# A change to a kernel

A Trainium2 kernel in raw Bass. Each change is traced through the code before it is run; then its result is given, and at the end why.

## The inputs

From the reference program:

~~~python
D_MODEL = 1024
BATCH = 1
SEQ = 512
DEPTH = 2
DEC_BATCH = 1
DEC_SEQ = 64
PAST_LEN = 256
CHUNK = 64
Q_BLOCK = 128
H_A = 8
HD_A = 64
W_A = H_A * HD_A
H_B = 8
HD_B = 64
W_B = H_B * HD_B
H_IDX = 8
D_IDX = 64
MAX_SELECT = 256
N_BUCKETS = 32
MAX_DISTANCE = 128
LN_EPS = 1e-5
ALPHA = (2 * DEPTH) ** 0.25
BETA = (8 * DEPTH) ** -0.25
SB_SCALE = HD_A ** -0.5
ATT_SCALE = HD_B ** -0.5
SPLIT_SIZES = (W_A, W_A, W_A, W_A, W_B, HD_B, HD_B, W_B, H_IDX * D_IDX, D_IDX, H_IDX, D_MODEL, D_MODEL)
D_IN = 4 * W_A + 2 * W_B + 2 * HD_B + H_IDX * D_IDX + D_IDX + H_IDX + 2 * D_MODEL
kernel_name = 'stickbreak_dsa_hybrid_stream_step'
_drawn_inputs = setup_inputs
def setup_inputs(seed: int = 0) -> dict:
    key = jax.random.key(seed)
    ks = jax.random.split(key, 18)
    nrm = jax.random.normal
    f32 = jnp.float32
    col_scale = jnp.concatenate([jnp.full((n,), s, f32) for n, s in zip(
        SPLIT_SIZES, (1.0, 1.0, BETA, 1.0, 1.0, 1.0, BETA, 1.0, 1.0, 1.0, 1.0, 1.0, 1.0))])
    return {
        'x_prompt': nrm(ks[0], (BATCH, SEQ, D_MODEL), f32),
        'x_sample': nrm(ks[1], (DEC_BATCH, DEC_SEQ, D_MODEL), f32),
        'cache_sb_k': nrm(ks[2], (DEPTH, DEC_BATCH, PAST_LEN, H_A, HD_A), f32),
        'cache_sb_v': BETA * nrm(ks[3], (DEPTH, DEC_BATCH, PAST_LEN, H_A, HD_A), f32),
        'cache_dsa_k': nrm(ks[4], (DEPTH, DEC_BATCH, PAST_LEN, HD_B), f32),
        'cache_dsa_v': BETA * nrm(ks[5], (DEPTH, DEC_BATCH, PAST_LEN, HD_B), f32),
        'cache_idx_k': nrm(ks[6], (DEPTH, DEC_BATCH, PAST_LEN, D_IDX), f32),
        'ln_in_g': 1.0 + 0.02 * nrm(ks[7], (D_MODEL,), f32),
        'ln_in_b': 0.02 * nrm(ks[8], (D_MODEL,), f32),
        'w_in': nrm(ks[9], (DEPTH, D_MODEL, D_IN), f32) * (D_MODEL ** -0.5) * col_scale,
        'b_in': 0.02 * nrm(ks[10], (DEPTH, D_IN), f32),
        'w_proj_a': nrm(ks[11], (DEPTH, W_A, D_MODEL), f32) * (W_A ** -0.5),
        'w_proj_b': nrm(ks[12], (DEPTH, W_B, D_MODEL), f32) * (W_B ** -0.5),
        'w_out': nrm(ks[13], (DEPTH, D_MODEL, D_MODEL), f32) * (D_MODEL ** -0.5) * BETA,
        'ln_g': 1.0 + 0.02 * nrm(ks[14], (DEPTH, D_MODEL), f32),
        'ln_b': 0.02 * nrm(ks[15], (DEPTH, D_MODEL), f32),
        'rel_bias': 0.2 * nrm(ks[16], (N_BUCKETS, H_B), f32),
    }
def setup_inputs(seed=0):
    import zlib
    import numpy as np
    out = dict(_drawn_inputs(seed))
    spreads = {}
    factors = {'cache_sb_k': 8.0,
     'cache_sb_v': 8.0,
     'cache_dsa_k': 5.506,
     'cache_dsa_v': 4.447,
     'cache_idx_k': 4.958,
     'ln_in_g': 2.79,
     'ln_in_b': 2.923,
     'w_proj_b': 3.886,
     'rel_bias': 8.0}
    for name, (base, spread) in spreads.items():
        noise = np.random.default_rng([zlib.crc32(name.encode()), seed]).standard_normal(out[name].shape)
        drawn = base * np.exp(spread * noise) if base else spread * noise
        out[name] = __import__('jax').numpy.asarray(drawn.astype(out[name].dtype))
    for name, factor in factors.items():
        out[name] = (out[name] * factor).astype(out[name].dtype)
    return out
~~~

## The kernel

This version passes the check below. Parts that the changes do not touch are left out, as marked.

~~~python
import numpy as np
import concourse.bass as bass
from concourse import mybir
from contextlib import ExitStack
D = 1024
DEPTH = 2
SEQ = 512
DEC = 64
PAST = 256
TOK = DEC + SEQ
KEYS = PAST + TOK
NH = 8
HD = 64
W = NH * HD
# ... lines 15 to 18 left out
SCALE = HD ** -0.5
N_BUCKETS = 32
MAX_DISTANCE = 128
K8 = D // 128
HALF = TOK // 2
PAIRS = NH // 2
# ... lines 25 to 40 left out
UNITS = ([("KI", 0)] + [("QI", m) for m in range(4)] + [("KV", 0)]
# ... lines 42 to 45 left out
U = {x: n for n, x in enumerate(UNITS)}
N_WO = U[("WO", 0)]
N_G = U[("GB", 0)]
# ... lines 49 to 68 left out
def act_evacs(u):
    return sum(1 for k, _ in UNITS[:u] if k != "PR")
BIAS_COL = {"QA": 0, "KA": 4, "VA": 8, "GA": 12, "QB": 16, "KV": 20, "GB": 21, "QI": 25, "KI": 29, "RA": 30, "RB": 38}
NBIAS = 46
TILES = [(0, DEC)] + [(DEC + 128 * i, 128) for i in range(4)]
PROMPT_I = [3, 2, 1]
IDX = [("p", i) for i in PROMPT_I] + [("s", 0)]
N_IDX = len(IDX)
BT_ORDER = IDX + [("p", 0)]
# ... lines 78 to 86 left out
    at = sum(128 * (j + 1) for j in range(i))
# ... lines 88 to 97 left out
A_UNITS = 8
# ... lines 99 to 101 left out
A_ROWS = ([(0, 512), (512, 512)], [(0, 384), (384, 128), (512, 384), (896, 128)],
          [(0, 256), (256, 256), (512, PAST + DEC)])
A_MASK_AT = (0, 128, 256)
S_HALF = (PAST + DEC) // 2
SS_KEYS = (128, 128, DEC)
def build(nc, A, outs):
# ... lines 108 to 111 left out
    scratch = nc.dram_tensor("rel_bias_rows", [128, NH, REL], f32, kind="Internal").ap()
    ctx = ExitStack()
    with ctx:
        def sb(name, shape, dt):
# ... lines 116 to 121 stand in the diff
        raw = [sb(f"raw{s}", [128, 2048], f32) for s in range(2)]
        w_hi = [sb(f"w_hi{s}", [128, 1024], f32r) for s in range(2)]
        w_lo = [sb(f"w_lo{s}", [128, 1024], f32r) for s in range(2)]
        qy = sb("qy", [128, 8, TOK], f32)
# ... lines 126 to 128 left out
        before = sb("before", [128, 640], bf16)
        before_s = sb("before_s", [128, PAST + DEC], bf16)
        bias_all = sb("bias_all", [128, DEPTH * NBIAS], f32)
        bias = sb("bias", [128, NBIAS], f32)
        bias_q = sb("bias_q", [128, 8], f32)
# ... lines 134 to 143 left out
        rstd = sb("rstd", [128, 5], f32)
        spare = sb("spare", [128, 1], f32)
        one_eps = sb("one_eps", [128, 3], f32)
        REGION = 19712
# ... lines 148 to 153 stand in the diff
        late_y_lo = sb("late_y_lo", [128, 8, TOK], f32r)
        late_m_hi = sb("late_m_hi", [128, 8, TOK], f32r)
        late_m_lo = sb("late_m_lo", [128, 8, TOK], f32r)
        sb("above_late", [128, REGION - 4 * 8 * TOK], f32)
        def view(at, *shape):
            n = int(np.prod(shape))
            assert at + n <= REGION, (at, n)
            v = attn[:, at:at + n]
            if len(shape) == 2:
                v = v.rearrange("p (a b) -> p a b", a=shape[0])
            if len(shape) == 3:
                v = v.rearrange("p (a b c) -> p a b c", a=shape[0], b=shape[1])
            return v
        o_qs, o_kt = PAIRS * SEQ, PAIRS * SEQ + PAIRS * 2 * DEC
        o_v = o_kt + PAIRS * KEYS
        o_x = o_v + 7 * W
        q_a = view(0, PAIRS, SEQ)
        q_s = view(o_qs, PAIRS, 2, DEC)
        past_a = view(0, 2, W)
        past_b = view(2 * W, 2, 128)
        past_i = view(2 * W + 256, 2, 128)
# ... lines 175 to 182 stand in the diff
        prob_T = view(o_x + 2 * KEYS + 3072, 4, 512)
        mask_bias = view(o_x + 2 * KEYS + 5120, 2, 512)
        gate = x_nat[:, :, :].rearrange("p a n -> p (a n)")[:, 0:8 * TOK].rearrange("p (m t) -> p m t", m=8)
        z_at = (o_x + 7808, o_x, o_x + 2688)
        z_slot = [view(at, 1024) for at in z_at]
        sp_slot = [view(at, 1024) for at in (o_x + 8832, o_x + 1664, o_x + 3712)]
        past_clamp = view(o_x + 6784, 1024)
        wt_slot = [view(at, 2, 512) for at in (o_x + 4736, o_x + 5760)]
        r0 = o_x + 4 * KEYS + N_SC + 2 * TOK
        rows = view(r0, NH, REL)
        const = view(r0 + NH * REL, 3, 128)
        onehot = view(r0 + NH * REL + 512, REL)
        bias_rows = view(r0 + NH * REL + 512 + REL, 128)
# ... lines 196 to 199 left out
        ps = ctx.enter_context(nc.psum_tensor("ps", [128, 8, 512], f32))
# ... lines 201 to 213 left out
        s_hi = sem("hi_ready")
        s_lo = sem("lo_ready")
# ... lines 216 to 224 left out
        s_pastT = sem("past_transposed")
        s_pastev = sem("past_evacuated")
        s_zero = sem("zeros_written")
# ... lines 228 to 234 stand in the diff
        s_relu = sem("relu_ready")
        s_acc = sem("score_accumulated")
        s_top = sem("top_step")
# ... lines 238 to 240 left out
        s_lg = sem("logits_done")
# ... lines 242 to 265 left out
        s_kept = sem("x_kept_in_dram")
# ... lines 267 to 291 left out
        def w_chunk(c, L):
            kind, n, _ = CHUNKS[c]
            slot = raw[c % 2]
# ... lines 295 to 309 left out
        def unit_views(u):
# ... lines 311 to 314 left out
            if kind == "WO":
                src = raw[c % 2][:, :].rearrange("p (k c) -> p k c", k=4)[:, 2 * at:2 * at + 2, :]
                j, q = divmod(u - N_WO, 4)
                dst = [(y[:, q, :] if j else x[u % 2][:, :]).rearrange("p (k c) -> p k c", k=2)
                       for x, y in ((w_hi, wo_hi), (w_lo, wo_lo))]
            else:
                cols = HD + NH if kind == "KI" else 128
                src = k8[:, :, 128 * at:128 * at + cols]
                dst = [x[u % 2][:, :].rearrange("p (k c) -> p k c", k=8)[:, :, 0:cols] for x in (w_hi, w_lo)]
# ... lines 324 to 328 left out
        def y_head(act, L, i):
# ... lines 330 to 332 left out
            nc.scalar.activation(late_y_hi[:, i, :], qy[:, y_row(i), :],
                                 mybir.ActivationFunctionType.Copy).then_inc(s_yhi, 1)
        @block.sync
        def _(sp):
            sp.dma_start(x_nat[0:DEC, 0, :], A["x_sample"][0]).then_inc(s_xin[0], 16)
            for t in range(1, 5):
                sp.dma_start(x_nat[:, t, :], A["x_prompt"][0, 128 * t - 128:128 * t]).then_inc(s_xin[t], 16)
            def weights(c, L):
                sp.wait_ge(s_lo, L * NU + 1 + (FIRST_UNIT[c - 1] if c >= 2 else 0))
                for dst, src in w_chunk(c, L):
                    sp.dma_start(dst, src).then_inc(s_arr[c % 2], 16)
# ... lines 344 to 355 left out
            for L in range(DEPTH):
                for c in range(NC):
# ... lines 358 to 366 left out
                    if c == 1:
                        sp.wait_ge(s_x0, L * 5 + 5)
                        sp.wait_ge(s_x, L * 5 + 5)
                        sp.dma_start(x_kept, x_nat[:, :, :].rearrange("p a n -> p (a n)")).then_inc(s_kept, 16)
                    if CHUNKS[c][0:2] == ("PR", 2):
                        sp.wait_ge(s_gate, L * 8 + 8)
                        sp.wait_ge(s_kept, L * 16 + 16)
# ... lines 374 to 381 left out
        def _(pe):
            mm = nc.tensor.matmul
# ... lines 384 to 396 left out
            def x_transpose(L, t):
                t0, n = TILES[t]
# ... lines 399 to 410 left out
            for L in range(DEPTH):
                def wait_evacuated(g):
                    if g >= 2:
                        u = max(n for n in range(N_WO) if GROUP[n] <= g - 2)
                        if UNITS[u][0] == "PR":
                            pe.wait_ge(s_mul, L * 16 + 2 * UNITS[u][1] + g - 2 - GROUP[u] + 1)
                        else:
                            pe.wait_ge(s_ev, L * (N_WO - 8) + act_evacs(u) + 1)
# ... lines 419 to 428 left out
                def dense(u):
                    kind, m = UNITS[u]
                    pe.wait_ge(s_lo, L * NU + u + 2)
                    _, hi, lo = unit_views(u)
# ... lines 433 to 443 left out
                def front(u, half):
# ... lines 445 to 451 left out
                    _, hi, lo = unit_views(u)
# ... lines 453 to 469 left out
                pe.wait_ge(s_ev, L * (N_WO - 8) + 1)
                for t in range(5):
                    t0 = TILES[t][0]
                    last = nc.tensor.transpose(ps[:, 4, 72 * t:72 * t + 72], tmp_T[0:72, 0, t0:t0 + 128],
# ... lines 474 to 478 left out
                for bank, src in ((4, past_i), (5, past_b)):
                    for r in range(2):
                        last = nc.tensor.transpose(ps[:, bank, 128 * r:128 * r + 128], src[:, r, :], ident)
                for m in range(PAIRS):
                    for r in range(2):
                        last = nc.tensor.transpose(ps[:, 6 + m // 2, 256 * (m % 2) + 128 * r:256 * (m % 2) + 128 * r + 128],
                                                   past_a[:, r, 128 * m:128 * m + 128], ident)
# ... lines 486 to 493 stand in the diff
                    ti, h = divmod(s, NH)
# ... lines 495 to 504 stand in the diff
                    wait_evacuated(g)
                    _, hi, lo = unit_views(u)
                    for half in range(2):
                        out = ps[:, 2 * (g % 2) + half, 0:HALF]
                        cols = slice(HALF * half, HALF * half + HALF)
                        for k in range(8):
                            if k % 2 == 0:
                                index_scores(s + 8 * half + k)
                            for i, (a, b) in enumerate(((hi, xT_hi), (hi, xT_lo), (lo, xT_hi))):
                                last = mm(out, a[:, k, :], b[:, k, cols], start=(k == 0 and i == 0),
# ... lines 515 to 519 left out
                def to_token_major(j):
                    kind, m = TR[j]
                    pe.wait_ge(s_ev, L * (N_WO - 8) + act_evacs(U[TR[j]]) + 1)
# ... lines 523 to 525 left out
                    for t in range(5):
                        t0 = TILES[t][0]
                        b = 4 + 2 * (j % 2) + t // 4
                        last = nc.tensor.transpose(ps[:, b, 128 * (t % 4):128 * (t % 4) + 128],
                                                   src[:, t0:t0 + 128], ident)
                    last.then_inc(s_tr, 1)
                for u in range(7, N_QA):
                    dense(u)
                    if L == 0 and u in (8, 9):
                        rel_rows(4 * (u - 8))
                    if L == 0 and u == 10:
                        pe.wait_ge(s_relc, NH)
                    if u in TR_AFTER:
# ... lines 539 to 554 stand in the diff
                    pe.wait_ge(s_pn, L * N_B + s + 1)
                    if s >= 2:
                        pe.wait_ge(s_ptev, L * N_B + s - 1)
                    for b in range((nk + 127) // 128):
                        kn = min(128, nk - 128 * b)
# ... lines 560 to 562 left out
                def weigh_values(p):
                    ti, m = divmod(p, PAIRS)
                    kind, i = BT_ORDER[ti]
                    _, _, n, _, nk, _, _ = tile_of(kind, i)
# ... lines 567 to 578 left out
                def qa_group(n, ks):
                    u = N_QA + n // 2
                    if ks[0] == 0:
                        if n % 2 == 0:
# ... lines 583 to 585 left out
                            else:
                                pe.wait_ge(s_ev, L * (N_WO - 8) + act_evacs(u))
                        else:
                            pe.wait_ge(s_qhev, L * PAIRS + n // 2 + 1)
                    _, hi, lo = unit_views(u)
# ... lines 591 to 597 left out
                def stick_z(p):
                    m, c = divmod(p, A_CHUNKS)
                    if c == 0:
                        pe.wait_ge(s_ev, L * (N_WO - 8) + act_evacs(N_QA + m) + 1)
# ... lines 602 to 605 left out
                    for i, at, nk in A_TILES[c]:
                        for hh in range(2):
                            half = slice(64 * hh, 64 * hh + 64)
# ... lines 609 to 615 left out
                def stick_transpose(p):
# ... lines 617 to 623 left out
                    for hh in range(2):
                        for i, at, nk in A_TILES[c]:
                            for b in range(i + 1):
                                src = (256 if c == 2 else 512) * hh + at + 128 * b
                                bank, dst = (2, src) if c == 2 else (2 + hh, at + 128 * b)
# ... lines 629 to 634 left out
                def stick_values(p):
# ... lines 636 to 638 left out
                    if p == 0:
                        pe.wait_ge(s_yb, L * NBP + NBP)
                        pe.wait_ge(s_ev, L * (N_WO - 8) + act_evacs(N_G))
                    elif c == 0:
                        pe.wait_ge(s_ya, L * 2 * PAIRS + 2 * m)
# ... lines 644 to 659 left out
                def dense_half(n, ks):
                    u = N_G + n // 2
                    if n % 2 == 0 and ks[0] == 0:
                        pe.wait_ge(s_lo, L * NU + u + 2)
                        if n:
                            pe.wait_ge(s_ev, L * (N_WO - 8) + act_evacs(u))
                        else:
                            pe.wait_ge(s_ptev, L * N_B + N_B)
                    _, hi, lo = unit_views(u)
# ... lines 669 to 675 left out
                pe.wait_ge(s_ev, L * (N_WO - 8) + act_evacs(N_QA))
# ... lines 677 to 701 left out
                def out_products(u, t, bank, first, last_k):
                    t0, nt = TILES[t]
                    _, hi, lo = unit_views(u)
# ... lines 705 to 711 left out
                for q in range(4):
                    pe.wait_ge(s_lo, L * NU + N_WO + q + 2)
# ... lines 714 to 722 left out
                for t in range(5):
# ... lines 724 to 727 left out
                    for q in range(4):
                        if t == 0:
                            pe.wait_ge(s_lo, L * NU + N_WO + 4 + q + 2)
# ... lines 731 to 735 left out
        def _(act):
            act_f = nc.scalar.activation
            def head_of(L, u):
# ... lines 739 to 746 left out
                elif u < N_WO + 4:
                    act.wait_ge(s_wou, L * 3 + u - 2 - N_WO + 1)
                else:
                    act.wait_ge(s_grp, L * NG + NG)
                src, hi, _ = unit_views(u)
                act_f(hi, src, ACT.Copy).then_inc(s_hi, 1)
            def norm_front(L):
                for t in range(6):
                    if t < 5:
                        act.wait_ge(s_mv, L * 5 + t + 1)
                        act_f(std[:, t:t + 1], mean_var[:, t, 1:2], ACT.Sqrt, bias=one_eps[:, 1:2]).then_inc(s_std, 1)
                    if L == DEPTH:
                        continue
                    if t == 1:
                        if L == 0:
                            act.wait_ge(s_biasT, 1)
                            act_f(bias_all[:, :], ps[:, 0, 0:DEPTH * NBIAS], ACT.Copy).then_inc(s_biasall, 1)
                        head_of(L, 0)
                        head_of(L, 1)
                    if t >= 1:
                        t0, n = TILES[t - 1]
                        for kk in range(2):
                            i = 2 * t - 2 + kk
                            act.wait_ge(s_xt, L * 10 + i + 1)
                            act_f(xT_hi[:, 4 * kk:4 * kk + 4, t0:t0 + n],
                                  ps[:, 4 + i % 4, 0:4 * n].rearrange("p (k n) -> p k n", k=4),
                                  ACT.Copy).then_inc(s_xhi, 1)
# ... lines 774 to 777 left out
            act_f(spare[:, 0:1], one_eps[:, 1:2], ACT.Sqrt).then_inc(s_spare, 1)
            norm_front(0)
            act.wait_ge(s_biasall, 1)
            for L in range(DEPTH):
                def head(u):
                    head_of(L, u)
                def evacuate(u):
                    kind, m = UNITS[u]
                    g = GROUP[u]
                    act.wait_ge(s_grp, L * NG + g + 1)
                    col = BIAS_COL[kind] + m
                    rows_in = HD + NH if kind == "KI" else 128
                    bank = 4 if 0 <= u - N_G < A_UNITS else 2 * (g % 2)
                    src = ps[0:rows_in, bank:bank + 2, 0:HALF]
# ... lines 792 to 808 stand in the diff
                            act.wait_ge(s_tr, L * N_TR + 5 + m - 1)
                        last = put(tmp_T[:, m % 2, :])
                    elif kind in ("GA", "GB"):
                        i = m if kind == "GA" else 4 + m
                        if u == N_G:
                            act.wait_ge(s_kept, L * 16 + 16)
                        last = put(gate[:, i, :], ACT.Identity)
# ... lines 816 to 822 left out
                    last.then_inc(s_ev, 1)
                def qa_half(n):
                    m = n // 2
                    if n % 2 == 0:
                        act.wait_ge(s_qh, L * PAIRS + m + 1)
# ... lines 828 to 832 left out
                        act_f(q_a[:, m, 0:HALF - DEC], ps[:, 7, DEC:HALF], ACT.Identity, bias=bias_q[:, m:m + 1],
                              scale=SCALE).then_inc(s_qhev, 1)
                    else:
                        u = N_QA + m
                        act.wait_ge(s_grp, L * NG + groups_through(u))
                        act_f(q_a[:, m, HALF - DEC:SEQ], ps[:, 7, 0:HALF], ACT.Identity, bias=bias_q[:, m:m + 1],
                              scale=SCALE).then_inc(s_ev, 1)
                        head(u + 2)
                act_f(bias[:, :], bias_all[:, L * NBIAS:(L + 1) * NBIAS], ACT.Copy).then_inc(s_biasq, 1)
                act.wait_ge(s_biasq, L * 3 + 1)
                act_f(bias_q[:, 0:4], bias[:, 0:4], ACT.Copy, scale=SCALE).then_inc(s_biasq, 1)
                act_f(bias_q[:, 4:8], bias[:, 16:20], ACT.Copy, scale=-SCALE).then_inc(s_biasq, 1)
# ... lines 845 to 847 left out
                evacuate(1)
                head(3)
                act.wait_ge(s_kin, L + 1)
                act_f(ki_nat[:, :, :], ps[:, 4, 0:360].rearrange("p (t c) -> p t c", t=5), ACT.Copy).then_inc(s_kinev, 1)
# ... lines 852 to 861 stand in the diff
                    evacuate(u)
                    head(u + 2)
                for s in range(NH * N_IDX):
                    _, _, n, _, nk, _, _ = tile_of(*IDX[s // NH])
                    act.wait_ge(s_is, L * NH * N_IDX + s + 1)
                    if s >= RELUS:
                        act.wait_ge(s_acc, L * NH * N_IDX + s - RELUS + 1)
                    act_f(relu[0:n, s % RELUS, 0:nk], ps[0:n, 4 + s % 4, 0:nk], ACT.Relu).then_inc(s_relu, 1)
                    if s == 17:
                        evacuate(U[("KV", 0)])
                    if s == 20:
                        head(U[("KV", 0)] + 2)
                evacuate(U[("KV", 0)] + 1)
                head(U[("KV", 0)] + 3)
                def token_major(j):
# ... lines 877 to 879 left out
                    if kind == "KV":
                        dst = kv_nat[:, 0:5, :]
                    elif kind == "KA":
                        dst = stage[:, m % 2, :].rearrange("p (t n) -> p t n", t=5)
# ... lines 884 to 887 left out
                    else:
                        if m == 0:
                            act.wait_ge(s_acc, L * NH * N_IDX + NH * N_IDX)
                        dst = v_a[:, 0:5, 128 * m:128 * m + 128]
                    act_f(dst, src, ACT.Copy).then_inc(s_trev, 1)
                for u in range(7, N_QA):
                    evacuate(u)
                    head(u + 2)
                    if L == 0 and u in (8, 9):
                        for h in range(4 * (u - 8), 4 * (u - 8) + 4):
                            act.wait_ge(s_relp, h + 1)
                            act_f(rows[:, h, :], ps[:, 4 + h % 4, 0:REL], ACT.Copy).then_inc(s_relc, 1)
# ... lines 900 to 902 left out
                def exp_row(s):
                    ti, h = divmod(s, NH)
                    _, _, n, _, nk, _, _ = tile_of(*BT_ORDER[ti])
# ... lines 906 to 909 left out
                    act_f(prob[0:n, s % P_SLOTS, 0:nk], prob[0:n, s % P_SLOTS, 0:nk], ACT.Exp, bias=row_min[0:n, c],
                          scale=-1.0, accum_out=row_sum[0:n, c]).then_inc(s_ex, 1)
                def move_probs(s):
                    ti, h = divmod(s, NH)
                    _, _, n, _, nk, _, _ = tile_of(*BT_ORDER[ti])
# ... lines 915 to 924 left out
                def log_term(p):
# ... lines 926 to 928 left out
                    act_f(x, x, ACT.Exp).then_inc(s_e, 1)
                    act.wait_ge(s_e, L * NP + p + 1)
                    act_f(x, x, ACT.Ln, bias=one_eps[:, 0:1]).then_inc(s_ln, 1)
# ... lines 932 to 934 left out
                    act_f(past_clamp[:, 0:w], z_slot[p % 3][:, 0:w], ACT.Relu, bias=one_eps[:, 2:3]).then_inc(s_past_clamp, 1)
# ... lines 936 to 948 left out
                def weights(p):
                    act.wait_ge(s_lw, L * NP + p + 1)
                    x = z_slot[p % 3][:, 0:A_WIDTH[p % A_CHUNKS]]
                    act_f(x, x, ACT.Exp).then_inc(s_aw, 1)
                def move_weights(p):
# ... lines 954 to 957 left out
                    if p % A_CHUNKS == 2:
                        act_f(wt[0:DEC, 1, 256:384], ps[0:DEC, 3, 256:384], ACT.Copy)
                        flat = wt.rearrange("p a n -> p (a n)")
                        act_f(flat[:, 0:768], ps[:, 2:4, :].rearrange("p a n -> p (a n)")[:, 0:768],
                              ACT.Copy).then_inc(s_wt, 1)
                    else:
                        act_f(wt, ps[:, 2:4, :], ACT.Copy).then_inc(s_wt, 1)
# ... lines 965 to 976 left out
                def silu(i):
                    n = Y_ORDER.index(i)
                    act.wait_ge(s_ev, L * (N_WO - 8) + act_evacs(N_G + n) + 1)
                    act_f(gate[:, i, :], gate[:, i, :], ACT.Silu).then_inc(s_silu, 1)
# ... lines 981 to 991 left out
                for u in range(N_G + A_UNITS + 3, N_WO):
# ... lines 993 to 996 left out
                    if kind == "PR":
                        act.wait_ge(s_pr, L * 8 + m + 1)
                        act_f(late_m_hi[:, m, :], qy[:, sig_slot("RA", m), :], ACT.Copy).then_inc(s_mhi, 1)
                act.wait_ge(s_spare, L + 1)
                act_f(spare[:, 0:1], one_eps[:, 1:2], ACT.Sqrt).then_inc(s_spare, 1)
# ... lines 1002 to 1005 left out
        def _(dve):
# ... lines 1007 to 1011 left out
            v.memset(x_nat[DEC:128, 0, :], 0.0).then_inc(s_const_b, 1)
# ... lines 1013 to 1027 left out
            def x_rest(L, t):
                t0, n = TILES[t]
                for kk in range(2):
                    i = 2 * t + kk
                    dve.wait_ge(s_xhi, L * 10 + i + 1)
                    hi = xT_hi[:, 4 * kk:4 * kk + 4, t0:t0 + n].bitcast(f32)
                    v.tensor_tensor(xT_lo[:, 4 * kk:4 * kk + 4, t0:t0 + n],
                                    ps[:, 4 + i % 4, 0:4 * n].rearrange("p (k n) -> p k n", k=4), hi,
                                    ALU.subtract).then_inc(s_xlo, 1)
# ... lines 1037 to 1047 left out
            for L in range(DEPTH):
                if L == 0:
# ... lines 1050 to 1052 left out
                    v.memset(before_s[:, 0:PAST], 0.0).then_inc(s_const_b, 1)
                    for n in range(2):
                        v.tensor_copy(before[:, 384 + 128 * n:512 + 128 * n], before_f).then_inc(s_const_b, 1)
                        r = slice(64 * n, 64 * n + 64)
                        v.tensor_copy(before_s[r, PAST:PAST + DEC], before_f[r, r]).then_inc(s_const_b, 1)
                    v.tensor_scalar(mask[:, 320:448], admit_f, -1.0, None, ALU.mult).then_inc(s_const_b, 1)
                    dve.wait_ge(s_rel, 32)
                    for h in range(NH):
# ... lines 1061 to 1067 stand in the diff
                dve.wait_ge(s_kinev, L + 1)
                N_TOP = 2 * (3 * (SEL_PROMPT // 8) + SEL_SAMPLE // 8) + 3
                def accumulate(ti):
                    kind, i = IDX[ti]
                    tt, _, n, _, nk, sc, _ = tile_of(kind, i)
                    acc = score[0:n, sc:sc + nk]
                    for h in range(NH):
                        s = NH * ti + h
                        dve.wait_ge(s_relu, L * NH * N_IDX + s + 1)
                        w = ki_nat[0:n, tt, HD + h:HD + h + 1]
                        if h == 0:
                            v.tensor_scalar(acc, relu[0:n, s % RELUS, 0:nk], w, None, ALU.mult).then_inc(s_acc, 1)
                        else:
                            dve.wait_ge(s_acc, L * NH * N_IDX + s)
                            v.scalar_tensor_tensor(acc, relu[0:n, s % RELUS, 0:nk], w, acc, ALU.mult,
# ... lines 1083 to 1088 stand in the diff
                    acc = score[0:n, sc:sc + nk]
                    if kind == "p":
                        v.memset(score[0:CHUNK, sc + nk - CHUNK:sc + nk], BARRED).then_inc(s_top, 1)
                        n_top += 1
# ... lines 1093 to 1100 left out
                    v.tensor_scalar(mask[0:n, mk:mk + nk], acc, TAKEN_BELOW, -NEG, ALU.is_gt,
                                    ALU.mult).then_inc(s_mask, 1)
                assert n_top == N_TOP
                def masked_logits(s):
                    ti, h = divmod(s, NH)
                    _, _, n, _, nk, _, _ = tile_of(*BT_ORDER[ti])
                    dve.wait_ge(s_lg, L * N_B + s + 1)
# ... lines 1108 to 1115 left out
                def normalise(p):
                    ti, m = divmod(p, PAIRS)
                    _, _, n, _, nk, _, _ = tile_of(*BT_ORDER[ti])
# ... lines 1119 to 1124 left out
                    for hh in range(2):
                        x = prob[0:n, c + hh, 0:nk]
                        v.tensor_scalar(x, x, row_inv[0:n, c + hh:c + hh + 1], None, ALU.mult).then_inc(s_pn, 1)
                def yb_out(p):
                    ti, m = divmod(p, PAIRS)
                    _, t0, n, _, _, _, _ = tile_of(*BT_ORDER[ti])
                    dve.wait_ge(s_pv, L * NBP + p + 1)
                    v.tensor_copy(qy[:, m, t0:t0 + n], ps[:, 6, 0:n]).then_inc(s_yb, 1)
# ... lines 1133 to 1168 left out
                def ya_out(m):
                    dve.wait_ge(s_av, L * NP + A_CHUNKS * m + A_CHUNKS)
                    v.tensor_copy(qy[:, 4 + m, 0:DEC], ps[:, 7, 0:DEC]).then_inc(s_ya, 1)
                    v.tensor_copy(qy[:, 4 + m, DEC:TOK], ps[:, 6, :]).then_inc(s_ya, 1)
# ... lines 1173 to 1189 left out
                dve.wait_ge(s_ya, L * 2 * PAIRS + 2 * PAIRS)
# ... lines 1191 to 1194 left out
                for m in range(8):
                    u = U[("PR", m)]
                    dve.wait_ge(s_ev, L * (N_WO - 8) + act_evacs(u))
                    for i, kind in enumerate(("RA", "RB")):
# ... lines 1199 to 1201 left out
                        v.tensor_tensor(sg, sg, ps[:, 2 * (g % 2):2 * (g % 2) + 2, 0:HALF], ALU.mult).then_inc(s_mul, 1)
# ... lines 1203 to 1206 left out
                def residual(j, t):
# ... lines 1208 to 1211 left out
                    bank = ((4, 5, 6, 7, 0), (1, 2, 3, 1, 2))[j][t]
                    v.scalar_tensor_tensor(xs, xs, ALPHA, ps[0:nt, bank, :], ALU.mult, ALU.add).then_inc(s_res, 1)
# ... lines 1214 to 1225 left out
        def _(pool):
            g = nc.gpsimd
            pool.sem_inc(s_lo, 1)
            for L in range(DEPTH):
                def rest(u):
                    pool.wait_ge(s_hi, L * NU + u + 1)
                    src, hi, lo = unit_views(u)
                    g.tensor_tensor(lo, src, hi.bitcast(f32), ALU.subtract).then_inc(s_lo, 1)
# ... lines 1234 to 1237 left out
                LS = slice(L, L + 1)
                for dst, src in ((past_i, A["cache_idx_k"]), (past_b, A["cache_dsa_k"])):
                    for hh in range(2):
                        g.dma_start(dst[:, :, HD * hh:HD * hh + HD],
                                    src[LS, 0].rearrange("o (r p) d -> p (o r) d", p=128)).then_inc(s_past, 16)
                g.dma_start(past_a[:, :, :],
                            A["cache_sb_k"][LS, 0].rearrange("o (r p) h d -> p (o r) (h d)", p=128)).then_inc(s_past, 16)
                g.dma_start(v_a[:, 5:7, :],
# ... lines 1246 to 1256 stand in the diff
                g.dma_start(ik_s[LS, 0].rearrange("o t d -> (o t) d"), ki_nat[0:DEC, 0, 0:HD]).then_inc(s_ki_st, 16)
                g.dma_start(ik_p[LS, 0].rearrange("o (t p) d -> p (o t) d", p=128), ki_nat[:, 1:5, 0:HD]).then_inc(s_ki_st, 16)
                def store(j):
                    pool.wait_ge(s_trev, L * N_TR + j + 1)
                    kind, m = TR[j]
                    if kind == "KV":
                        for c, (o_s, o_p) in enumerate(((dk_s, dk_p), (dv_s, dv_p))):
                            g.dma_start(o_s[LS, 0].rearrange("o t d -> (o t) d"),
                                        kv_nat[0:DEC, 0, HD * c:HD * c + HD]).then_inc(s_kv_st, 16)
                            g.dma_start(o_p[LS, 0].rearrange("o (t p) d -> p (o t) d", p=128),
                                        kv_nat[:, 1:5, HD * c:HD * c + HD]).then_inc(s_kv_st, 16)
                    elif kind == "KA":
                        s = stage[:, m % 2, :].rearrange("p (t n) -> p t n", t=5)
                        g.dma_start(sbk_s[LS, 0, :, 2 * m:2 * m + 2].rearrange("o t h d -> (o t) (h d)"),
                                    s[0:DEC, 0, :]).then_inc(s_ka_st[m % 2], 16)
                        g.dma_start(sbk_p[LS, 0, :, 2 * m:2 * m + 2].rearrange("o (t p) h d -> p (o t) (h d)", p=128),
                                    s[:, 1:5, :]).then_inc(s_ka_st[m % 2], 16)
                    elif m == 3:
                        g.dma_start(sbv_s[LS, 0].rearrange("o t h d -> (o t) (h d)"), v_a[0:DEC, 0, :]).then_inc(s_va_st, 16)
                        g.dma_start(sbv_p[LS, 0].rearrange("o (t p) h d -> p (o t) (h d)", p=128),
                                    v_a[:, 1:5, :]).then_inc(s_va_st, 16)
                def masked_bias(s):
                    ti, h = divmod(s, NH)
                    kind, i = BT_ORDER[ti]
                    _, _, n, _, nk, _, mk = tile_of(kind, i)
                    pool.wait_ge(s_mask, L * N_IDX + min(ti + 1, N_IDX))
                    if s >= 2:
                        pool.wait_ge(s_rm, L * N_B + s - 1)
                    if kind == "s":
                        far, bn = PAST - 128, bias_near[0:n, h, 0:128 + DEC]
                    elif i:
                        far, bn = nk - 256, bias_near[:, h, :]
# ... lines 1289 to 1293 left out
                    g.tensor_tensor(mb[:, far:nk], mask[0:n, mk + far:mk + nk], bn, ALU.add).then_inc(s_mb, 1)
                for u in range(4, N_QA + 2):
                    if u == N_QA:
                        pool.wait_ge(s_bn, 16)
# ... lines 1298 to 1305 stand in the diff
                    masked_bias(s)
                    if s == 3:
                        store(N_TR - 1)
                    if s % 2 == 1 and QA_HALF_AT.get(s // 2 - 1, 0) % 2 == 1:
                        rest(N_QA + QA_HALF_AT[s // 2 - 1] // 2 + 2)
                def log_weight(p):
# ... lines 1312 to 1314 left out
                    g.tensor_tensor(z, z, sp_slot[p % 3][:, 0:w], ALU.subtract).then_inc(s_lw, 1)
# ... lines 1316 to 1323 left out
                def y_rest(i):
                    pool.wait_ge(s_yhi, L * 8 + Y_ORDER.index(i) + 1)
                    g.tensor_tensor(late_y_lo[:, i, :], qy[:, y_row(i), :], late_y_hi[:, i, :].bitcast(f32),
                                    ALU.subtract).then_inc(s_ylo, 1)
# ... lines 1328 to 1332 left out
                for u in range(N_G + A_UNITS + 3, N_WO):
                    kind, m = UNITS[u]
                    rest(u + 2)
                    if kind == "PR":
                        pool.wait_ge(s_mhi, L * 8 + m + 1)
                        g.tensor_tensor(late_m_lo[:, m, :], qy[:, sig_slot("RA", m), :],
                                        late_m_hi[:, m, :].bitcast(f32), ALU.subtract).then_inc(s_mlo, 1)
# ... lines 1340 to 1349 left out
def constants():
# ... lines 1351 to 1356 left out
    half, exact = N_BUCKETS // 2, N_BUCKETS // 4
# ... lines 1358 to 1362 left out
    one = (np.arange(N_BUCKETS)[:, None] == bucket[None, :]).astype(np.float32)
# ... lines 1364 to 1383 left out
~~~

## The check

Each version is built for the chip and then run in the instruction-level simulator with its race detector on. The run must end, and the outputs must be finite and agree with the reference within bounds. A version can fail by a data race, a semaphore race, a deadlock, NaN or inf, wrong values, a read of memory that it has not written, or a refusal by the build. The simulator fills memory that was never written with NaN and refuses most reads of bytes that still belong to an earlier tile.

## Change 1, to the kernel above

~~~diff
--- before.py
+++ after.py
@@ -116,6 +116,8 @@
             return ctx.enter_context(nc.sbuf_tensor(name, shape, dt))
         def sem(name):
             return ctx.enter_context(nc.semaphore(name))
+        with nc.sbuf_tensor("q_hi", [128, 4, TOK], f32r) as q_hi, nc.sbuf_tensor("q_lo", [128, 4, TOK], f32r) as q_lo:
+            pass
         x_nat = sb("x_nat", [128, 5, D], f32)
         xT_hi = sb("xT_hi", [128, K8, TOK], f32r)
         xT_lo = sb("xT_lo", [128, K8, TOK], f32r)
@@ -148,6 +150,10 @@
         with nc.sbuf_tensor("attn", [128, REGION], f32) as attn:
             pass
         with ExitStack() as layout:
+            layout.enter_context(nc.sbuf_tensor("below_keys", [128, PAIRS * SEQ + PAIRS * 2 * DEC + PAIRS * KEYS + 7 * W], f32))
+            kb_hi, kb_lo, ki_hi, ki_lo = (layout.enter_context(nc.sbuf_tensor(n, [128, KEYS], f32r))
+                                          for n in ("kb_hi", "kb_lo", "ki_hi", "ki_lo"))
+        with ExitStack() as layout:
             wo_hi = layout.enter_context(nc.sbuf_tensor("wo_hi", [128, 4, 1024], f32r))
             wo_lo = layout.enter_context(nc.sbuf_tensor("wo_lo", [128, 4, 1024], f32r))
         late_y_hi = sb("late_y_hi", [128, 8, TOK], f32r)
@@ -175,8 +181,6 @@
         kT_a = view(o_kt, PAIRS, KEYS)
         v_a = view(o_v, 7, W)
         relu = view(o_v, RELUS, 512)
-        kb2 = view(o_x, 2, KEYS)
-        ki2 = view(o_x + 2 * KEYS, 2, KEYS)
         score = view(o_x + 4 * KEYS, N_SC)
         tmp_T = view(o_x + 4 * KEYS + N_SC, 2, TOK)
         prob = view(o_x + 2 * KEYS, P_SLOTS, 512)
@@ -228,7 +232,10 @@
         s_grp = sem("dense_group_done")
         s_ev = sem("dense_evacuated")
         s_pr = sem("merged_ready")
-        s_dup = sem("keys_duplicated")
+        s_kilo = sem("index_key_lo_ready")
+        s_kblo = sem("softmax_key_lo_ready")
+        s_qilo = sem("index_query_lo_ready")
+        s_qblo = sem("softmax_query_lo_ready")
         s_kin = sem("ki_transposed")
         s_kinev = sem("ki_nat_ready")
         s_is = sem("index_scores_done")
@@ -486,8 +493,9 @@
                 last.then_inc(s_pastT, 1)
                 dense(3)
                 dense(4)
-                pe.wait_ge(s_pastev, L * 5 + 5)
-                pe.wait_ge(s_dup, L * 64 + 32)
+                pe.wait_ge(s_pastev, L * 3 + 3)
+                pe.wait_ge(s_kilo, L * 4 + 4)
+                pe.wait_ge(s_qilo, L * 4 + 4)
                 pe.wait_ge(s_ev, L * (N_WO - 8) + 5)
                 pe.wait_ge(s_kinev, L + 1)
                 def index_scores(s):
@@ -495,10 +503,13 @@
                     tt, t0, n, k0, nk, _, _ = tile_of(*IDX[ti])
                     if s >= 4:
                         pe.wait_ge(s_relu, L * NH * N_IDX + s - 2)
-                    for hh in range(2):
-                        p = slice(64 * hh, 64 * hh + 64)
-                        mm(ps[0:n, 4 + (s + hh) % 4, 0:nk], qy[p, h // 2, t0:t0 + n], ki2[p, hh, k0:k0 + nk],
-                           start=True, stop=True).then_inc(s_is, 1)
+                    for i, (q, k) in enumerate(((q_hi, ki_hi), (q_hi, ki_lo), (q_lo, ki_hi))):
+                        for hh in range(2):
+                            p = slice(64 * hh, 64 * hh + 64)
+                            last = mm(ps[0:n, 4 + (s + hh) % 4, 0:nk], q[p, h // 2, t0:t0 + n], k[p, k0:k0 + nk],
+                                      start=(i == 0), stop=(i == 2))
+                            if i == 2:
+                                last.then_inc(s_is, 1)
                 def dense_with_scores(u, s):
                     g = GROUP[u]
                     pe.wait_ge(s_lo, L * NU + u + 2)
@@ -539,16 +550,20 @@
                         to_token_major(TR_AFTER[u])
                 to_token_major(N_TR - 1)
                 pe.wait_ge(s_bn, 16)
-                pe.wait_ge(s_dup, L * 64 + 64)
+                pe.wait_ge(s_kblo, L * 2 + 2)
+                pe.wait_ge(s_qblo, L * 4 + 4)
                 def logits(p):
                     ti, m = divmod(p, PAIRS)
                     tt, t0, n, k0, nk, _, _ = tile_of(*BT_ORDER[ti])
                     if p >= 2:
                         pe.wait_ge(s_rm, L * N_B + 2 * p - 2)
-                    for hh in range(2):
-                        half = slice(64 * hh, 64 * hh + 64)
-                        mm(ps[0:n, (2 * p + hh) % 4, 0:nk], qy[half, 4 + m, t0:t0 + n], kb2[half, hh, k0:k0 + nk],
-                           start=True, stop=True).then_inc(s_lg, 1)
+                    for i, (q, k) in enumerate(((q_hi, kb_hi), (q_hi, kb_lo), (q_lo, kb_hi))):
+                        for hh in range(2):
+                            half = slice(64 * hh, 64 * hh + 64)
+                            last = mm(ps[0:n, (2 * p + hh) % 4, 0:nk], q[half, m, t0:t0 + n], k[half, k0:k0 + nk],
+                                      start=(i == 0), stop=(i == 2))
+                            if i == 2:
+                                last.then_inc(s_lg, 1)
                 def transpose_probs(s):
                     ti, h = divmod(s, NH)
                     _, _, n, _, nk, _, _ = tile_of(*BT_ORDER[ti])
@@ -792,17 +807,27 @@
                     def put(dst, func=ACT.Identity, b=None, scale=1.0, s=src):
                         return act_f(dst.rearrange("p (a n) -> p a n", a=2), s, func,
                                      bias=bias[0:rows_in, col:col + 1] if b is None else b, scale=scale)
+                    def put_keys(dst):
+                        for half in range(2):
+                            act_f(dst[64 * half:64 * half + 64, PAST:KEYS].rearrange("p (a n) -> p a n", a=2),
+                                  ps[0:64, bank:bank + 2, 0:HALF], ACT.Identity, bias=bias[0:64, col:col + 1])
                     if kind in ("KI", "KV"):
+                        put_keys(ki_hi if kind == "KI" else kb_hi)
                         last = put(tmp_T[0:rows_in, 0 if kind == "KI" else 1, :])
                     elif kind == "QI":
+                        if m == 0:
+                            act.wait_ge(s_kept, L * 16 + 16)
+                        put(q_hi[:, m, :])
                         last = put(qy[:, m, :])
                     elif kind == "QB":
+                        put(q_hi[:, m, :], b=bias_q[:, 4 + m:5 + m], scale=-SCALE)
                         last = put(qy[:, 4 + m, :], b=bias_q[:, 4 + m:5 + m], scale=-SCALE)
                     elif kind == "KA":
                         last = put(kT_a[:, m, PAST:KEYS])
                     elif kind == "VA":
                         if m == 0:
-                            act.wait_ge(s_dup, L * 64 + 64)
+                            act.wait_ge(s_kilo, L * 4 + 4)
+                            act.wait_ge(s_kblo, L * 2 + 2)
                         if m == 1:
                             act.wait_ge(s_tr, L * N_TR + 1)
                         if m >= 2:
@@ -852,10 +877,8 @@
                 evacuate(2)
                 head(4)
                 act.wait_ge(s_pastT, L + 1)
-                for bank, dst in ((4, ki2), (5, kb2)):
-                    for hh in range(2):
-                        p = slice(64 * hh, 64 * hh + 64)
-                        act_f(dst[p, hh, 0:PAST], ps[p, bank, 0:PAST], ACT.Copy).then_inc(s_pastev, 1)
+                for bank, dst in ((4, ki_hi), (5, kb_hi)):
+                    act_f(dst[:, 0:PAST], ps[:, bank, 0:PAST], ACT.Copy).then_inc(s_pastev, 1)
                 act_f(kT_a[:, :, 0:PAST], ps[:, 6:8, :].rearrange("p a (b n) -> p (a b) n", b=2),
                       ACT.Copy).then_inc(s_pastev, 1)
                 for u in range(3, 5):
@@ -1061,7 +1084,22 @@
                         v.tensor_scalar(rel_wide[0:N_BUCKETS, h, :], neg_one[0:N_BUCKETS, :], 1.0,
                                         rel_in[0:N_BUCKETS, h:h + 1], ALU.mult, ALU.mult).then_inc(s_relw, 1)
                     dve.wait_ge(s_const_b, 11)
+                def query_lo(u):
+                    m = UNITS[u][1]
+                    dve.wait_ge(s_ev, L * (N_WO - 8) + act_evacs(u) + 1)
+                    v.tensor_tensor(q_lo[:, m, :], qy[:, m, :], q_hi[:, m, :].bitcast(f32), ALU.subtract).then_inc(s_qilo, 1)
+                dve.wait_ge(s_ev, L * (N_WO - 8) + 1)
+                for half in range(2):
+                    v.tensor_tensor(ki_lo[64 * half:64 * half + 64, PAST:KEYS], tmp_T[0:64, 0, :],
+                                    ki_hi[0:64, PAST:KEYS].bitcast(f32), ALU.subtract).then_inc(s_kilo, 1)
+                query_lo(1)
                 dve.wait_ge(s_pastT, L + 1)
+                for n, (bank, hi, lo) in enumerate(((4, ki_hi, ki_lo), (5, kb_hi, kb_lo))):
+                    dve.wait_ge(s_pastev, L * 3 + n + 1)
+                    v.tensor_tensor(lo[:, 0:PAST], ps[:, bank, 0:PAST], hi[:, 0:PAST].bitcast(f32),
+                                    ALU.subtract).then_inc(s_kilo, 1)
+                for u in range(2, 5):
+                    query_lo(u)
                 for hh in range(2):
                     v.memset(q_s[64 * (1 - hh):64 * (1 - hh) + 64, :, hh, :], 0.0).then_inc(s_zero, 1)
                 n_top = 0
@@ -1083,6 +1121,11 @@
                                                    ALU.add).then_inc(s_acc, 1)
                 for ti in range(N_IDX):
                     accumulate(ti)
+                    if ti == 2:
+                        dve.wait_ge(s_ev, L * (N_WO - 8) + act_evacs(U[("KV", 0)]) + 1)
+                        for half in range(2):
+                            v.tensor_tensor(kb_lo[64 * half:64 * half + 64, PAST:KEYS], tmp_T[0:64, 1, :],
+                                            kb_hi[0:64, PAST:KEYS].bitcast(f32), ALU.subtract).then_inc(s_kblo, 1)
                 dve.wait_ge(s_acc, L * NH * N_IDX + NH * N_IDX)
                 for ti, (kind, i) in enumerate(IDX):
                     tt, _, n, _, nk, sc, mk = tile_of(kind, i)
@@ -1246,11 +1289,10 @@
                             A["cache_sb_v"][LS, 0].rearrange("o (r p) h d -> p (o r) (h d)", p=128)).then_inc(s_past, 16)
                 g.dma_start(kv_nat[:, 5:7, HD:2 * HD],
                             A["cache_dsa_v"][LS, 0].rearrange("o (r p) d -> p (o r) d", p=128)).then_inc(s_past, 16)
-                def duplicate(unit, slot, dst):
-                    pool.wait_ge(s_ev, L * (N_WO - 8) + act_evacs(unit) + 1)
-                    for hh in range(2):
-                        g.dma_start(dst[64 * hh:64 * hh + 64, hh, PAST:KEYS], tmp_T[0:64, slot, :]).then_inc(s_dup, 16)
-                duplicate(U[("KI", 0)], 0, ki2)
+                def softmax_query_lo(u):
+                    m = UNITS[u][1]
+                    pool.wait_ge(s_ev, L * (N_WO - 8) + act_evacs(u) + 1)
+                    g.tensor_tensor(q_lo[:, m, :], qy[:, 4 + m, :], q_hi[:, m, :].bitcast(f32), ALU.subtract).then_inc(s_qblo, 1)
                 rest(2)
                 rest(3)
                 pool.wait_ge(s_kinev, L + 1)
@@ -1298,8 +1340,8 @@
                         masked_bias(0)
                         masked_bias(1)
                     rest(u)
-                    if u == U[("KV", 0)] + 1:
-                        duplicate(U[("KV", 0)], 1, kb2)
+                    if UNITS[u - 2][0] == "QB":
+                        softmax_query_lo(u - 2)
                     if u - 2 in TR_AFTER:
                         store(TR_AFTER[u - 2])
                 for s in range(2, N_B):
~~~

### Trace

1. Hunks in order.
   - `q_hi`, `q_lo` (f32r, [128,4,576]) are opened and closed just before `x_nat`, so they lie under it.
   - `kb_hi, kb_lo, ki_hi, ki_lo` (f32r, [128,832]) are laid over `attn` above `below_keys`; views `kb2`, `ki2` go.
   - `s_dup` goes; `s_kilo`, `s_kblo`, `s_qilo`, `s_qblo` come.
   - PE: start waits, and `index_scores` and `logits` become three products each (banks 4-7 and 0-3).
   - ACT: `put_keys`, extra `put(q_hi...)`, a `s_kept` wait, VA waits, past evacuation as three instructions.
   - DVE: `query_lo`, `ki_lo`, past lows, `kb_lo`.
   - Pool: `duplicate` goes, `softmax_query_lo` comes.

2. Addresses. `q_hi` is 4·576·4 = 9216 bytes and both take 18432; `x_nat` is 5·1024·4 = 20480, so both fit under it. `gate` is the first 8·576 floats of `x_nat`: `q_hi` lies on gate rows 0-3 and `q_lo` on rows 4-7. `below_keys` is 2048+512+3328+3584 = 9472 floats, which equals `o_x`. Four times 832 = 3328 floats fill exactly the former `kb2`+`ki2` span, and `score` starts at `o_x + 3328`. No net SBUF growth appears.

3. Is `x_nat` still needed when QI 0 writes `q_hi`? Its readers are the norm, the transposes and the copy to `x_kept`. SP issues that copy after `s_x >= L*5+5`, and ACT now has `act.wait_ge(s_kept, L * 16 + 16)` at m == 0. The transposes precede the QI 0 group on PE, whose matmuls complete in program order, and ACT waits on `s_grp`. That closes the overwrite. For a cycle: SP's copy at c == 1 needs the norm and, through `weights(1)`, `s_lo >= L*NU+1`; neither needs `evacuate(1)`. SP lines 358 to 366 are left out; nothing printed before the copy waits on later ACT work.

4. Does `gate` overwrite live queries? GB 0 is written after its dense group; PE enters `dense_half(0)` only after `s_ptev >= L*N_B+N_B`, so every logit has been computed and its probabilities transposed. Rows 0-3 belong to GA, and N_G is the unit carrying the first gate wait. The reload of `x_nat` waits for all eight `s_gate`. Ordered.

5. Key writes. KI evacuation: `put_keys(ki_hi)` reads `ps[0:64, ...]` and writes partitions 0-63, then 64-127, columns 256-831; then `put(tmp_T)` carries `s_ev`. The Trainium skill states that ScalarE's queue is strict FIFO. Is it enough that only the third instruction increments? The accepted pattern of two `wt` copies with one increment in `move_weights` is of that form, with in-order ACT work, and DVE waits for `s_ev`. Output partitions 64 with input 0 is a whole-quadrant shift. On DVE, `ki_lo[64:128]` reads `tmp_T[0:64]` and `ki_hi[0:64]`: both inputs start in quadrant 0, so the hang described by the Trainium skill for two SBUF inputs in different quadrants does not arise.

6. Past columns. Both `past_i` halves hold the same 64 features, so the transpose in bank 4 has duplicates on partitions 64-127, and one full copy fills `ki_hi[:, 0:256]`; bank 5 likewise gives `kb_hi`. ACT increments `s_pastev` 1, 2, 3. DVE waits 1 then reads bank 4 while ACT may read bank 5; it waits 2 then reads bank 5 while ACT reads banks 6-7. Can PE overwrite bank 4 or 5 early? It waits `s_pastev` 3 and `s_kilo` 4 (two halves plus two pasts), so no. Layer 1 wants 6 and 8, matching the per-layer counts. Every column 0-831 of all four tensors is therefore written; `kb_lo` 256-831 comes through `s_kblo`.

7. DVE order for L = 0: KI `s_ev` 1, `query_lo(1)` needs 2, past needs `s_pastT`, `query_lo(2..4)` need up to 5. ACT goes evacuate 0, 1, ki_nat, 2, past, 3, 4 without waiting on these lows. PE runs `dense(3)`, `dense(4)` before waiting `s_qilo` 4. No cycle.

8. Does the DVE wait between the `accumulate` calls lock up? After ti = 2 it has consumed s = 0..23. It wants KV evacuated (`s_ev` 6), which ACT does after s == 17. Through s = 17 ACT needs from DVE only `s_acc` for s-RELUS+1, at most 17, already supplied. ACT proceeds to s = 24 whether or not DVE has returned. Acyclic.

9. Index products. For s = 0, hh = 0 uses bank 4 and hh = 1 bank 5; interleaving keeps each group in its own bank, so one group's start flag does not clear the other's bits. The two row tiles never share a bank. s = 4 reuses banks 4, 5 after `s_relu >= 2`; s = 30 uses banks 6, 7 after `s_relu >= 28`. `s_is` rises once per head, on i == 2, hh = 0 first. Logits likewise: p = 2 reuses banks 0, 1 after `s_rm >= 2`. All operands are f32r with both halves on matching partitions. The skill does not forbid an f32r row tile at partition 64, though no printed line of the earlier kernel shows one.

10. Does a QB evacuation overwrite `q_hi[:, m]` while scores read it? The KV evacuation at s == 17 does not touch it; unit 6 onward is evacuated after the relu loop, which waited for all 32 `s_is`. Pool writes `q_lo` after that `s_ev`. `rest(u)` itself follows `head(u)`, after `evacuate(u-2)`, so Pool's wait is already met; four QB units give `s_qblo` 4 per layer. Pool touches only SBUF.

11. `tmp_T` reuse: VA 0 overwrites slot 0 and waits `s_kilo` 4 and `s_kblo` 2; VA 1 (slot 1) also waits for the PE read by `s_tr`, and follows VA 0 on ACT. The removed DMA reader is replaced in full. `prob` starts at `o_x+1664`, over `ki_hi`/`ki_lo`, and is written only after index scores are accumulated. `z_slot[1]` lies on `kb_hi`/`kb_lo`, the same span `kb2` held until the logits ended; its writer's lines are left out.

12. Values: hi·hi + hi·lo + lo·hi drops only lo·lo, the same split as the dense units. QB's high and full copies share scale and bias.

13. The riskiest new access is `q_hi` over `x_nat`, closed by the `s_kept` wait at QI 0 and by `s_ptev` before the gates. What remains is f32r row tiling and selection sensitivity, neither shown to fail. The forecast is a pass.

Verdict before the run: it passes the check (chance of passing: 80 in 100).

### Result

The version passed the check.

## Why change 1 passed

A near version failed with a data race:

~~~text
RaceCondition: Serialization hazard (Pool instruction with Q7 core 4 writing SBUF partitions 64-79 then Pool instruction with Q7 core 0 writing SBUF partitions 64-79): the earlier instruction is Pool instruction #22 and engine Pool is only synchronized with Pool instructions through #21 when the current instruction issues; two Q7 cores both reading, or both writing, the same 16 SBUF partitions at the same time can corrupt data and hang the Pool engine (seen on trn2 hardware). Make the Pool engine wait for the earlier instruction's completion before it issues the current one.
Earlier instruction:
[cut]
~~~

From that version to this one (the hunks that bear on the fault; 7 others are left out):

~~~diff
--- before.py
+++ after.py
@@ -1129,4 +1122,9 @@
                 for ti in range(N_IDX):
                     accumulate(ti)
+                    if ti == 2:
+                        dve.wait_ge(s_ev, L * (N_WO - 8) + act_evacs(U[("KV", 0)]) + 1)
+                        for half in range(2):
+                            v.tensor_tensor(kb_lo[64 * half:64 * half + 64, PAST:KEYS], tmp_T[0:64, 1, :],
+                                            kb_hi[0:64, PAST:KEYS].bitcast(f32), ALU.subtract).then_inc(s_kblo, 1)
                 dve.wait_ge(s_acc, L * NH * N_IDX + NH * N_IDX)
                 for ti, (kind, i) in enumerate(IDX):
@@ -1292,16 +1290,8 @@
                 g.dma_start(kv_nat[:, 5:7, HD:2 * HD],
                             A["cache_dsa_v"][LS, 0].rearrange("o (r p) d -> p (o r) d", p=128)).then_inc(s_past, 16)
-                def softmax_key_lo():
-                    pool.wait_ge(s_ev, L * (N_WO - 8) + act_evacs(U[("KV", 0)]) + 1)
-                    for half in range(2):
-                        g.tensor_tensor(kb_lo[64 * half:64 * half + 64, PAST:KEYS], tmp_T[0:64, 1, :],
-                                        kb_hi[0:64, PAST:KEYS].bitcast(f32), ALU.subtract).then_inc(s_kblo, 1)
                 def softmax_query_lo(u):
                     m = UNITS[u][1]
                     pool.wait_ge(s_ev, L * (N_WO - 8) + act_evacs(u) + 1)
-                    for hh in range(2):
-                        own, other = slice(64 * hh, 64 * hh + 64), slice(64 - 64 * hh, 128 - 64 * hh)
-                        g.tensor_tensor(q_split[other, 2 * m + hh, :], qy[own, 4 + m, :],
-                                        q_split[own, 2 * m + hh, :].bitcast(f32), ALU.subtract).then_inc(s_qblo, 1)
+                    g.tensor_tensor(q_lo[:, m, :], qy[:, 4 + m, :], q_hi[:, m, :].bitcast(f32), ALU.subtract).then_inc(s_qblo, 1)
                 rest(2)
                 rest(3)
@@ -1351,6 +1341,4 @@
                         masked_bias(1)
                     rest(u)
-                    if u == U[("KV", 0)] + 2:
-                        softmax_key_lo()
                     if UNITS[u - 2][0] == "QB":
                         softmax_query_lo(u - 2)
~~~

The place most easily broken is Pool work on half the partitions. In the near version `softmax_key_lo` ran on Pool; its second half wrote `kb_lo[64:128]`. Cores count from the operand's start partition, so core 0 wrote 64-79, which core 4 writes in a 128-partition instruction such as `rest(u)`. The call stood right after `rest(u)` at `u == U[("KV", 0)] + 2`, and its only wait, on `s_ev`, covers ACT's work and not that subtraction. The message fits: core 4 then core 0, both writing 64-79, with #22 not yet waited for. It does not name the pair; `rest(7)` against the second half is likely. The near `softmax_query_lo`, with output `q_split[other, ...]` starting at 64 for hh = 0, has the same shape but comes later.

Here both `kb_lo` halves are on `v.tensor_tensor` after `ti == 2`, behind a wait for KV's `s_ev`, and `softmax_query_lo` is one instruction over all 128 partitions, so core k meets only its own 16. The original `duplicate` used Pool DMAs, not Pool compute.

The deciding rule is the message's; the Trainium skill's GPSIMD page agrees that consecutive Pool instructions are no barrier between cores.

The trace in hindsight. The pass rests on steps 3, 4, 6, 8, 10 and 11, which close overlays, lows and slot reuse with printed waits. What was missed: step 10 closes the Pool work with "Pool touches only SBUF" and never compares start partitions between neighbouring Pool instructions, the fault the near version had; step 5 tests the half-partition writes only on ACT and DVE. Step 3 rests partly on left-out SP lines, step 8 on the unprinted `RELUS` and score calls, step 11 on the unprinted first writers of `prob` and `z_slot`. The pass settles, for the simulator, the doubts on f32r operands at partition 64 and on selection sensitivity; chip behaviour is not run.

To carry over. When a change adds Pool compute on part of the partitions, count its Q7 cores from each operand's start partition and compare them with the Pool instructions before it that no wait covers; a 64-start write beside a full-width one shares partitions between different cores.
